# A change to a kernel

A Trainium2 kernel in Tile. Each change is traced through the code before it is run; then its result is given, and at the end why.

## The inputs

From the reference program:

~~~python
D_MODEL = 2048
BATCH = 1
SEQ = 256
DEPTH = 1
MIX_WIDTH = D_MODEL
ATTN_WIDTH = MIX_WIDTH // 2
CONV_WIDTH = MIX_WIDTH - ATTN_WIDTH
HEAD_DIM = 128
N_HEADS = ATTN_WIDTH // HEAD_DIM
CONV_GROUP = 128
N_CONV_GROUPS = CONV_WIDTH // CONV_GROUP
CONV_K = 3
IN_WIDTH = 3 * ATTN_WIDTH + 3 * CONV_WIDTH
MOBA_BLOCK = 256
MOBA_TOPK = 3
Q_CHUNK = 32
D_FF = 5632
FFN_CONV_K = 3
EPS = 1e-6
NEG_INF = -1e30
kernel_name = "hybrid_moba_shortconv_convffn_block"
_drawn_inputs = setup_inputs
def setup_inputs(seed: int = 0) -> dict:
    key = jax.random.key(seed)
    ks = jax.random.split(key, 20)
    f32 = jnp.float32
    nrm = lambda k, shape, s: jax.random.normal(k, shape, f32) * s
    gain = lambda k, shape: 1.0 + 0.02 * jax.random.normal(k, shape, f32)
    return {
        "x": jax.random.normal(ks[0], (BATCH, SEQ, D_MODEL), f32),
        "c": jax.random.normal(ks[1], (BATCH, D_MODEL), f32),
        "w_ada": nrm(ks[2], (DEPTH, D_MODEL, 6 * D_MODEL), 0.5 * D_MODEL ** -0.5),
        "b_ada": nrm(ks[3], (DEPTH, 6 * D_MODEL), 0.02),
        "norm1_g": gain(ks[4], (DEPTH, D_MODEL)),
        "w_in": nrm(ks[5], (DEPTH, D_MODEL, IN_WIDTH), D_MODEL ** -0.5),
        "q_norm_g": gain(ks[6], (DEPTH, HEAD_DIM)),
        "k_norm_g": gain(ks[7], (DEPTH, HEAD_DIM)),
        "conv_w": nrm(ks[8], (DEPTH, CONV_K, CONV_WIDTH), CONV_K ** -0.5),
        "conv_b": nrm(ks[9], (DEPTH, CONV_WIDTH), 0.02),
        "attn_out_g": gain(ks[10], (DEPTH, ATTN_WIDTH)),
        "conv_out_g": gain(ks[11], (DEPTH, CONV_WIDTH)),
        "w_out": nrm(ks[12], (DEPTH, MIX_WIDTH, D_MODEL), MIX_WIDTH ** -0.5),
        "norm2_g": gain(ks[13], (DEPTH, D_MODEL)),
        "w_ffn_up": nrm(ks[14], (DEPTH, D_MODEL, 2 * D_FF), D_MODEL ** -0.5),
        "ffn_conv_w": nrm(ks[15], (DEPTH, FFN_CONV_K, 2 * D_FF), FFN_CONV_K ** -0.5),
        "ffn_conv_b": nrm(ks[16], (DEPTH, 2 * D_FF), 0.02),
        "w_ffn_down": nrm(ks[17], (DEPTH, D_FF, D_MODEL), D_FF ** -0.5),
    }
def setup_inputs(seed=0):
    import zlib
    import numpy as np
    out = dict(_drawn_inputs(seed))
    spreads = {}
    factors = {'norm1_g': 7.366,
     'q_norm_g': 8.0,
     'k_norm_g': 8.0,
     'conv_b': 8.0,
     'attn_out_g': 8.0,
     'conv_out_g': 8.0,
     'norm2_g': 8.0,
     'ffn_conv_b': 8.0}
    for name, (base, spread) in spreads.items():
        noise = np.random.default_rng([zlib.crc32(name.encode()), seed]).standard_normal(out[name].shape)
        drawn = base * np.exp(spread * noise) if base else spread * noise
        out[name] = __import__('jax').numpy.asarray(drawn.astype(out[name].dtype))
    for name, factor in factors.items():
        out[name] = (out[name] * factor).astype(out[name].dtype)
    return out
~~~

## The kernel

This version passes the check below.

~~~python
from contextlib import ExitStack
import concourse.bass as bass
import concourse.tile as tile
from concourse import mybir
from concourse.masks import make_identity
from concourse._compat import with_exitstack
F32 = mybir.dt.float32
F32R = mybir.dt.float32r
AF = mybir.ActivationFunctionType
ALU = mybir.AluOpType
AX = mybir.AxisListType
P = 128
D = 2048
S = 256
NK = D // P
ATT = 1024
HD = 128
NH = 8
DFF = 5632
EPS = 1e-6
SCALE = HD ** -0.5
NEG = -1e30
SH1, SC1, G1, SH2, SC2, G2 = range(6)
CFG = {'ada': [[3, 12, 512, False, 51, 12], [3, 0, 512, True, 58, 2], [2, 0, 1024, False, 24, 17],
         [0, 4, 512, True, 5, 6], [2, 8, 1024, False, 28, 20], [1, 8, 1024, False, 7, 15], [4, 4, 512, True, 38, 9],
         [5, 0, 1024, False, 86, 25], [4, 8, 512, False, 46, 13], [0, 2, 256, False, 0, 7], [1, 2, 256, True, 0, 6],
         [4, 0, 512, True, 49, 1], [1, 4, 512, False, 2, 6], [0, 8, 512, True, 11, 8], [3, 4, 512, True, 36, 8],
         [0, 12, 512, False, 15, 9], [4, 12, 512, False, 60, 10], [5, 8, 1024, False, 107, 10]],
 'bufs': [43, 10, 5, 3, 2],
 'turns': [['k', 0, 2], ['c', 0, 2], ['g', 0, 2], ['x', 0, 2], ['v', 0, 2], ['q', 0, 2], ['v', 2, 4], ['x', 2, 4],
           ['k', 2, 4], ['q', 2, 4], ['c', 2, 4], ['g', 2, 4], ['g0', 4, 8], ['x0', 4, 8], ['k0', 4, 8],
           ['v1', 4, 8], ['x1', 4, 8], ['g1', 4, 8], ['q1', 4, 8], ['c1', 4, 8], ['q0', 4, 8], ['v0', 4, 8],
           ['k1', 4, 8], ['c0', 4, 8], ['k0', 8, 16], ['q0', 8, 16], ['q1', 8, 16], ['v0', 8, 16], ['k1', 8, 16],
           ['c0', 8, 16], ['v1', 8, 16], ['x0', 8, 16], ['g0', 8, 16], ['c1', 8, 16], ['x1', 8, 16],
           ['g1', 8, 16]],
 'fill': [[3, 8]],
 'fill_at': [0, 3, 1],
 'tr3': 1,
 'split': [4, 8],
 'segs': [8, 5, 5, 4],
 'heads': [1, 4, 4, 2, 0, 4, 3, 0],
 'head_steps': [1, 1, 2, 3, 4],
 'conv': [[1, 2, 2, 5, 4, 6, 7, 8], [2, 3, 3, 3, 2, 3, 2, 6]],
 'qk': [[2, 6], [0, 7]],
 'norms': [50, 55],
 'x1': 54,
 'fcols': 3,
 'hold': [3, 2, 0],
 'evac': [4, 0, 0],
 'sq': [4, 6, 0],
 'tr': [5, 6, 1],
 'part': 0,
 'up': [[1, 3], [1, 3], [0, 0], [2, 2]],
 'gate': [-21, -14, -2, -11],
 'cls': {'add': 2,
         'h2_rest': 0,
         'att_n': 1,
         'qk_norm': 0,
         'out_norm': 0,
         'cols': -1,
         'conv_q': 1,
         'att_q': 0,
         'up_gate': 2,
         'hold_a': 0,
         'spread': 2,
         'conv_m': 2,
         'ffn_cols': 2,
         'h_chunks': -1,
         'evac_a': -1,
         'evac_down': 1,
         'conv_p': -1,
         'up_conv': 2,
         'att_p': 2,
         'ss_part': 2,
         'up_sum': 0,
         'sq_out': 1,
         'att_s': -1,
         'tr_out': 1,
         'evac': 1,
         'qk_stat': 0,
         'load_x': 0,
         'att_t': 1,
         'att_o': 2,
         'gate_down': 2,
         'conv_g': 0,
         'conv_c': 2,
         'evac_in': 0,
         'qk_root': 0,
         'evac_out': 1},
 'la': 2,
 'h_act': True,
 'h_lag': 1,
 'hi_late': [2, 3, 4, 5, 6, 7, 8, 10, 12, 15, 18, 19, 27, 31, 42, 44, 49, 50, 52, 53, 54, 56, 57, 63, 67, 70, 71,
             75, 76, 78, 80, 82, 86, 89, 90, 92, 93, 95, 96, 98, 100, 107, 108, 109, 110, 113, 115, 117, 118, 119,
             120, 123, 126, 128, 129, 130, 133, 135, 136, 137, 138, 140, 143, 146, 147, 148, 154, 155, 158, 159,
             162, 164, 166, 167, 171, 172, 174, 175, 176, 177, 178, 179, 180, 182, 184, 185, 189, 190, 194, 196]}
@with_exitstack
def tile_block(
    ctx: ExitStack,
    tc: tile.TileContext,
    x, c, w_ada, b_ada, norm1_g, w_in, q_norm_g, k_norm_g, conv_w, conv_b,
    attn_out_g, conv_out_g, w_out, norm2_g, w_up, fcw, fcb, w_down, out,
):
    nc = tc.nc
    mm = nc.tensor.matmul
    act = nc.scalar.activation
    V = nc.vector
    const = ctx.enter_context(tc.tile_pool(name="const", bufs=1))
    sb = ctx.enter_context(tc.tile_pool(name="sb", bufs=1))
    ps = ctx.enter_context(tc.tile_pool(name="ps", bufs=1, space=bass.MemoryType.PSUM))
    ctx.enter_context(tc.manual_schedule())
    def bank(name):
        return ps.tile([P, 512], F32, tag="b", bufs=8, name=name)
    def t2k(name, dt=F32):
        return sb.tile([P, 512], dt, tag="t2k", bufs=N_T2K, name=name)
    def t1k(name, dt=F32):
        return sb.tile([P, 256], dt, tag="t1k", bufs=N_T1K, name=name)
    def small(n, name):
        return sb.tile([P, n], F32, tag="small", bufs=16, name=name, padded_shape=[P, 32])
    def t4k(name):
        return sb.tile([P, 1024], F32, tag="t4k", bufs=N_T4K, name=name)
    N_T2K, N_T1K, N_RAW, N_HL, N_T4K = CFG["bufs"]
    def rows(name, srcs):
        n = sum(r for _, r in srcs)
        t = const.tile([n, P], F32, name=name)
        at = 0
        for src, r in srcs:
            nc.scalar.dma_start(t[at:at + r, :], src)
            at += r
        return t, n
    def by_p(v):
        return v.rearrange("(r p) -> r p", p=P)
    vc, _ = rows("vc", [(by_p(c[0]), 16)])
    vb, nb = rows("vb", [(by_p(norm1_g[0]), 16), (by_p(b_ada[0]), 96)])
    ident = const.tile([P, P], F32, name="ident")
    make_identity(nc, ident)
    ones = const.tile([P, P], F32, name="ones")
    nc.vector.memset(ones, 1.0)
    c32 = const.tile([P, P], F32, name="c32")
    nc.vector.memset(c32, 1.0 / 32.0)
    mask = const.tile([P, 384], F32, name="mask")
    nc.gpsimd.memset(mask, 0.0)
    for a in (0, 256):
        nc.gpsimd.affine_select(out=mask[:, a:a + 128], in_=mask[:, a:a + 128],
                                compare_op=ALU.is_ge, fill=NEG, base=0,
                                pattern=[[-1, 128]], channel_multiplier=1)
    def to_cols(v, n, name):
        p = bank("pv_" + name)
        nc.tensor.transpose(p[:, :n], v[:n, :], ident[:n, :n])
        t = const.tile([P, n], F32, name=name)
        V.tensor_copy(t, p[:, :n])
        return t
    def rsqrt_a(ss, n, scale):
        m, t = small(n, "rsm"), small(n, "rst")
        V.tensor_scalar(m, ss, scale, EPS, op0=ALU.mult, op1=ALU.add)
        act(t, m, AF.Sqrt)
        return m, t
    def rsqrt_b(r, m, t):
        V.reciprocal(out=r, in_=t)
        V.scalar_tensor_tensor(out=t, in0=r, scalar=-0.5, in1=r, op0=ALU.mult, op1=ALU.mult)
        V.tensor_tensor(out=t, in0=t, in1=m, op=ALU.mult)
        V.scalar_tensor_tensor(out=r, in0=t, scalar=1.5, in1=r, op0=ALU.add, op1=ALU.mult)
    def rsqrt(r, ss, n, scale):
        rsqrt_b(r, *rsqrt_a(ss, n, scale))
    pending, ready = [], []
    def want(issue):
        pending.append(issue)
    def load_next():
        if pending:
            t = sb.tile([P, 4, 512], F32, tag="raw", bufs=N_RAW, name="raw")
            pending.pop(0)(t)
            ready.append(t)
    def take():
        t = ready.pop(0)
        return t
    def w_load(w, k0, nk, cols):
        def issue(t):
            if len(cols) == 1:
                a, n = cols[0]
                nc.sync.dma_start(
                    t[:, :nk, :n], w[0, k0 * P:(k0 + nk) * P, a:a + n].rearrange("(k p) f -> p k f", p=P))
            else:
                at = 0
                for a, n in cols:
                    nc.sync.dma_start(
                        t[:, :nk, at:at + n],
                        w[0, k0 * P:(k0 + nk) * P, a:a + n].rearrange("(k p) f -> p k f", p=P))
                    at += n
        return issue
    splits, halfway = [], []
    def split_hi(nk):
        t = take()
        hi = sb.tile([P, 4, 512], F32R, tag="hi", bufs=N_HL, name="hi")
        act(hi[:, :nk], t[:, :nk], AF.Copy)
        halfway.append((t, hi, nk))
    def split_lo():
        t, hi, nk = halfway.pop(0)
        lo = sb.tile([P, 4, 512], F32R, tag="lo", bufs=N_HL, name="lo")
        V.tensor_tensor(out=lo[:, :nk], in0=t[:, :nk], in1=hi[:, :nk].bitcast(F32), op=ALU.subtract)
        splits.append((hi, lo))
        load_next()
    csil = const.tile([P, NK], F32, name="csil")
    crep = const.tile([P, NK, 32], F32, name="crep")
    A1 = const.tile([P, NK], F32, name="A1")
    B1 = const.tile([P, NK], F32, name="B1")
    A2 = const.tile([P, NK], F32, name="A2")
    B2 = const.tile([P, NK], F32, name="B2")
    class Ada:
        def __init__(self, part, c0, n, pe):
            self.part, self.c0, self.n, self.pe = part, c0, n, pe
            self.rows = 2048 // n
            self.tiles = NK // self.rows
            self.nch = n // P
            self.acc = None
        def want(self, r):
            a = self.part * D + self.c0 * P
            k0 = r * self.rows
            def issue(t):
                nc.sync.dma_start(self.view(t), w_ada[0, k0 * P:(k0 + self.rows) * P, a:a + self.n]
                                  .rearrange("(k p) f -> p k f", p=P))
            return issue
        def view(self, t):
            return t.rearrange("p a b -> p (a b)").rearrange("p (k f) -> p k f", f=self.n)
        def consume(self, r):
            t = self.view(take())
            if r == self.tiles - 1 and self.gate():
                a = self.part * D + self.c0 * P
                self.bias = []
                for i in range(0, self.n, 512):
                    b = t2k(f"gb{self.part}_{self.c0}")
                    nc.sync.dma_start(b[0:1, :], b_ada[0:1, a + i:a + i + 512])
                    self.bias.append(b)
            if r == 0:
                what = f"ada{self.part}_{self.c0}"
                self.acc = (bank(what) if self.pe else t4k(what) if self.n > 512 else t2k(what))[:, :self.n]
            for j in range(self.rows):
                i = self.rows * r + j
                if self.pe:
                    q = 32 * (j % 4)
                    mm(self.acc[q:q + 32, :], crep[:, i, :], t[:, j, :],
                       start=(r == 0 and j < 4), stop=(r == self.tiles - 1 and j >= self.rows - 4),
                       tile_position=(0, q))
                elif i == 0:
                    V.tensor_scalar(self.acc, t[:, j, :], csil[:, i:i + 1], None, op0=ALU.mult)
                else:
                    V.scalar_tensor_tensor(out=self.acc, in0=t[:, j, :], scalar=csil[:, i:i + 1],
                                           in1=self.acc, op0=ALU.mult, op1=ALU.add)
            load_next()
        def gate(self):
            return self.part in (G1, G2)
        def evac(self):
            if self.pe:
                ev = t2k(f"adae{self.part}_{self.c0}")[:, :self.n]
                act(ev, self.acc, AF.Copy)
                self.acc = ev
            if self.gate():
                for i, b in enumerate(self.bias):
                    a = self.acc[0:1, i * 512:(i + 1) * 512]
                    V.scalar_tensor_tensor(out=a, in0=b[0:1, :], scalar=32.0 if self.pe else 1.0, in1=a,
                                           op0=ALU.mult, op1=ALU.add)
        def cols(self):
            m = self.nch
            z = small(8, "adaz")[:, :m]
            for h in range(0, m, 4):
                n = min(4, m - h)
                p = bank(f"adac{self.part}_{self.c0}")
                for k in range(n):
                    nc.tensor.transpose(p[:, k * P:(k + 1) * P], self.acc[:, (h + k) * P:(h + k + 1) * P], ident)
                if self.pe:
                    V.tensor_reduce(out=z[:, h:h + n],
                                    in_=p[:, :n * P].rearrange("p (k j r) -> p k j r", j=4, r=32)[:, :, :, 0],
                                    axis=AX.X, op=ALU.add)
                else:
                    for k in range(n):
                        act(self.acc[:, (h + k) * P:(h + k + 1) * P], p[:, k * P:(k + 1) * P], AF.Copy,
                            accum_out=z[:, h + k:h + k + 1])
            done.update((self.part, self.c0 + k) for k in range(m))
            b = bcol[:, self.part * NK + self.c0:self.part * NK + self.c0 + m]
            s = slice(self.c0, self.c0 + m)
            if self.part in (SH1, SH2):
                V.tensor_tensor(out=(B1 if self.part == SH1 else B2)[:, s], in0=z, in1=b, op=ALU.add)
            else:
                A, g = (A1, g1n) if self.part == SC1 else (A2, gain["n2"])
                V.scalar_tensor_tensor(out=z, in0=z, scalar=1.0, in1=b, op0=ALU.add, op1=ALU.add)
                V.tensor_tensor(out=A[:, s], in0=z, in1=g[:, s], op=ALU.mult)
        def spread(self):
            for i in range(0, self.n, 512):
                p = bank(f"adab{self.part}_{self.c0}")
                a = self.acc[:, i:i + 512]
                mm(p, c32 if self.pe else ones, a, start=True, stop=True)
                act(a, p, AF.Copy)
                gB[self.part, self.c0 // 4 + i // 512] = a
    gB = {}
    slots, tasks, extra = [], {}, {}
    def at(i, f, *a):
        tasks.setdefault(i, []).append((CFG["cls"].get(f.__name__, 0), f, a))
    done = set()
    now = [0]
    hT = {}
    pacc = {}
    mainp = {}
    QK = ["q0", "k0", "v0", "q1", "k1", "v1"]
    CV = ["c0", "x0", "g0", "c1", "x1", "g1"]
    COL = {"q0": 0, "q1": 1, "k0": 2, "k1": 3, "v0": 4, "v1": 5, "g0": 6, "g1": 7, "c0": 8, "c1": 9,
           "x0": 10, "x1": 11}
    def halves(v):
        return v[:, :256], v[:, 256:]
    def mm_tok(key, hi, lo, kts, nk, first, last, by_t=False):
        if first:
            mainp[key] = [bank(f"m{key}{t}") for t in range(2)]
        order = [(k, t) for t in range(2) for k in range(nk)] if by_t else [(k, t) for k in range(nk) for t in range(2)]
        for k, t in order:
            o = mainp[key][t]
            a, b = (v[:, t * P:(t + 1) * P] for v in kts[k])
            mm(o, a, hi[:, k], start=(first and k == 0), stop=False)
            mm(o, a, lo[:, k], start=False, stop=False)
            mm(o, b, hi[:, k], start=False, stop=(last and k == nk - 1))
    def evac_in(f):
        if in_last.get(f) == now[0]:
            done.add(f)
        for t in range(2):
            p = mainp[f][t]
            if (f, t) not in pacc:
                pacc[f, t] = t2k(f"pa_{f}{t}")
                act(pacc[f, t], p, AF.Copy)
            else:
                V.tensor_tensor(out=pacc[f, t], in0=p, in1=pacc[f, t], op=ALU.add)
    in_last = {}
    def pair_load(k, f):
        def issue(t):
            nc.sync.dma_start(t.rearrange("p (k h) f -> p k (h f)", k=2),
                              w_in[0, k * P:(k + 2) * P, COL[f] * 512:COL[f] * 512 + 1024]
                              .rearrange("(k p) f -> p k f", p=P))
        return issue
    turns, upto = [], {}
    for f, ka, kb in CFG["turns"]:
        fs, step = ((f,), 4) if f in COL else ((f + "0", f + "1"), 2)
        for g in fs:
            assert upto.get(g, 0) == ka
            upto[g] = kb
        turns += [(fs, k) for k in range(ka, kb, step)]
    assert len(upto) == 12 and set(upto.values()) == {16}
    uses = {}
    for i, (fs, _) in enumerate(turns):
        for f in fs:
            uses.setdefault(f, []).append(i)
    for i, (fs, k) in enumerate(turns):
        def near(f, d):
            u = uses[f]
            n = u.index(i) + d
            return 0 <= n < len(u) and abs(u[n] - i) <= 2
        def go(hi, lo, fs=fs, k=k, new=[not near(f, -1) for f in fs], end=[not near(f, 1) for f in fs]):
            m = 4 // len(fs)
            for h, f in enumerate(fs):
                mm_tok(f, hi[:, h::len(fs)], lo[:, h::len(fs)], [halves(hT[k + j]) for j in range(m)], m, new[h], end[h])
        slots.append((pair_load(k, fs[0]) if len(fs) == 2 else w_load(w_in, k, 4, [(COL[fs[0]] * 512, 512)]), 4, go))
        for f in fs:
            if not near(f, 1):
                at(len(slots), evac_in, f)
            if i == uses[f][-1]:
                in_last[f] = len(slots)
    N_IN = len(slots)
    mixT = {}
    x1, x1T = {}, {}
    ss2 = const.tile([P, 4, 2], F32, name="ss2")
    rAC = {}
    def load_x():
        for t in range(2):
            for f in range(4):
                x1[t, f] = t2k(f"x1_{t}{f}")
                nc.sync.dma_start(x1[t, f], x[0, t * P:(t + 1) * P, f * 512:(f + 1) * 512])
    def evac_a(f):
        done.add("ea")
        for t in range(2):
            y = t2k(f"y{f}{t}")
            V.scalar_tensor_tensor(out=y, in0=mainp["A", f][t], scalar=rAC["A"][:, t:t + 1], in1=gB[G1, f],
                                   op0=ALU.mult, op1=ALU.mult)
            V.tensor_tensor(out=x1[t, f], in0=y, in1=x1[t, f], op=ALU.add)
    def evac_c(f):
        assert "ea" in done and "part" in done
        done.add(f"ev{f}")
        for t in range(2):
            y = t2k(f"z{f}{t}")
            V.scalar_tensor_tensor(out=y, in0=mainp["C", f][t], scalar=rAC["C"][:, t:t + 1], in1=gB[G1, f],
                                   op0=ALU.mult, op1=ALU.mult)
            V.tensor_tensor(out=x1[t, f], in0=y, in1=x1[t, f], op=ALU.add)
    ya = {}
    def hold_a(f):
        assert ("A", f) in done
        for t in range(2):
            ya[t, f] = t2k(f"y{f}{t}")
            act(ya[t, f], mainp["A", f][t], AF.Copy, scale=rAC["A"][:, t:t + 1])
    def evac_out(f):
        assert ("C", f) in done
        done.add(f"ev{f}")
        for t in range(2):
            y = ya[t, f]
            V.scalar_tensor_tensor(out=y, in0=mainp["C", f][t], scalar=rAC["C"][:, t:t + 1], in1=y,
                                   op0=ALU.mult, op1=ALU.add)
            V.tensor_tensor(out=y, in0=y, in1=gB[G1, f], op=ALU.mult)
            V.tensor_tensor(out=x1[t, f], in0=y, in1=x1[t, f], op=ALU.add)
    def sq_out(f):
        assert f"ev{f}" in done
        done.add(f"sq{f}")
        for t in range(2):
            act(t2k("x1s"), x1[t, f], AF.Square, accum_out=ss2[:, f, t:t + 1])
    def tr_out(f):
        assert f"ev{f}" in done
        done.add(f"tr{f}")
        for h in range(2):
            p = bank(f"x1t{f}{h}")
            for k in range(2):
                for t in range(2):
                    nc.tensor.transpose(p[:, k * 256 + t * P:k * 256 + (t + 1) * P],
                                        x1[t, f][:, (2 * h + k) * P:(2 * h + k + 1) * P], ident)
            x1T[f * 2 + h] = t2k(f"x1T{f}{h}")
            act(x1T[f * 2 + h], p, AF.Copy)
    def ss_part():
        assert {"sq0", "sq1", "sq2"} <= done
        done.add("part")
        V.tensor_reduce(out=ss2[:, 3], in_=ss2[:, :3].rearrange("p f t -> p t f"), axis=AX.X, op=ALU.add)
        V.tensor_scalar(ss2[:, 3], ss2[:, 3], 1.0 / D, EPS, op0=ALU.mult, op1=ALU.add)
        act(small(2, "pre"), ss2[:, 3], AF.Sqrt)
    seq = [(g, part, k) for part, k0 in (("A", 0), ("C", 8)) for k in (k0, k0 + 4) for g in (0, 1)]
    seq += [(g, part, k) for g in (2, 3) for part, k0 in (("A", 0), ("C", 8)) for k in (k0, k0 + 4)]
    for n, (f, part, k) in enumerate(seq):
        def go(hi, lo, part=part, f=f, k=k, tf=n == len(seq) - 1):
            mm_tok((part, f), hi, lo, [halves(mixT[k + j]) for j in range(4)], 4, k % 8 == 0, k % 8 == 4, tf)
            if k % 8 == 4:
                done.add((part, f))
        slots.append((w_load(w_out, k, 4, [(f * 512, 512)]), 4, go))
        i = len(slots)
        if f < 3 and k == 4:
            at(i + CFG["hold"][f], hold_a, f)
        elif f < 3 and k == 12:
            at(i + CFG["evac"][f], evac_out, f)
            at(i + CFG["sq"][f], sq_out, f)
            at(i + CFG["tr"][f], tr_out, f)
        elif f == 3 and k == 4:
            at(i, evac_a, f)
            at(i + CFG["part"], ss_part)
    N_OUT = len(slots)
    h2T, gT, zp = {}, {}, {}
    def norm2():
        assert {"tr0", "tr1", "ev3"} <= done
        m, q, r = small(2, "n2m"), small(2, "n2q"), small(2, "n2r")
        for g, i in fill_a:
            g.consume(i)
        for t in range(2):
            act(t2k("x1s"), x1[t, 3], AF.Square, accum_out=q[:, t:t + 1])
        V.scalar_tensor_tensor(out=m, in0=q, scalar=1.0 / D, in1=ss2[:, 3], op0=ALU.mult, op1=ALU.add)
        act(q, m, AF.Sqrt)
        rsqrt_b(r, m, q)
        d = t1k("n2d")
        for t in range(2):
            V.tensor_scalar(d[:, t * P:(t + 1) * P], ident, r[:, t:t + 1], None, op0=ALU.mult)
        p = bank("n2b")
        mm(p[:, :256], ones, d, start=True, stop=True)
        for g, i in fill_b:
            g.consume(i)
        rB.append(t1k("rB"))
        act(rB[0], p[:, :256], AF.Copy)
        h2_chunks(range(cut[0]), p[:, :256])
    rB = []
    def h2_rest(ks):
        h2_chunks(ks, rB[0])
    def h2_chunks(ks, rB):
        assert all((part, c) in done for part in (SC2, SH2) for c in ks)
        ts = {}
        for n in range(len(ks) + 1):
            if n < len(ks):
                k = ks[n]
                xt = x1T[k // 2][:, (k % 2) * 256:(k % 2) * 256 + 256]
                t = ts[k] = t1k("h2f")
                V.scalar_tensor_tensor(out=t, in0=xt, scalar=A2[:, k:k + 1], in1=rB, op0=ALU.mult, op1=ALU.mult)
                h2T[k] = t2k(f"h2_{k}", F32R)
                act(h2T[k][:, :256], t, AF.Identity, bias=B2[:, k:k + 1])
            if n:
                k = ks[n - 1]
                V.scalar_tensor_tensor(out=h2T[k][:, 256:], in0=ts[k], scalar=B2[:, k:k + 1],
                                       in1=h2T[k][:, :256].bitcast(F32), op0=ALU.add, op1=ALU.subtract)
    at(N_OUT, evac_c, 3)
    at(N_OUT + CFG["tr3"], tr_out, 3)
    at(N_OUT, norm2)
    ub, uy = {}, {}
    def up_sum(grp):
        new = grp not in ub
        c = [t2k(f"ub{grp}") for _ in range(2)]
        for ft in range(4):
            act(c[ft // 2][:, (ft % 2) * 256:(ft % 2) * 256 + 256], zp[grp][ft][:, 256:], AF.Copy)
        for ft in range(4):
            d = c[ft // 2][:, (ft % 2) * 256:(ft % 2) * 256 + 256]
            V.tensor_tensor(out=d, in0=zp[grp][ft][:, :256], in1=d, op=ALU.add)
        if new:
            ub[grp] = c
        else:
            for a, b in zip(ub[grp], c):
                V.tensor_tensor(out=a, in0=a, in1=b, op=ALU.add)
        del zp[grp]
    def up_conv(grp):
        uy[grp] = [t2k(f"uy{grp}") for _ in range(2)]
        for w in range(2):
            for j in range(2):
                i = w * 44 + 2 * grp + j
                b, y = (v[w][:, j * 256:(j + 1) * 256] for v in (ub[grp], uy[grp]))
                act(y, b, AF.Identity, bias=fcols[3][:, i:i + 1], scale=fcols[2][:, i:i + 1])
        for w in range(2):
            for j in range(2):
                i = w * 44 + 2 * grp + j
                b, y = (v[w][:, j * 256:(j + 1) * 256] for v in (ub[grp], uy[grp]))
                V.scalar_tensor_tensor(out=y[:, 1:], in0=b[:, :255], scalar=fcols[1][:, i:i + 1], in1=y[:, 1:],
                                       op0=ALU.mult, op1=ALU.add)
                V.scalar_tensor_tensor(out=y[:, 2:], in0=b[:, :254], scalar=fcols[0][:, i:i + 1], in1=y[:, 2:],
                                       op0=ALU.mult, op1=ALU.add)
        del ub[grp]
        act(uy[grp][0], uy[grp][0], AF.Silu)
    def up_gate(grp):
        g, u = uy.pop(grp)
        V.tensor_tensor(out=g, in0=g, in1=u, op=ALU.mult)
        hi, lo = t2k(f"gh{grp}", F32R), t2k(f"gl{grp}", F32R)
        act(hi, g, AF.Copy)
        V.tensor_tensor(out=lo, in0=g, in1=hi.bitcast(F32), op=ALU.subtract)
        for j in range(2):
            gT[2 * grp + j] = (hi[:, j * 256:(j + 1) * 256], lo[:, j * 256:(j + 1) * 256])
    dacc = {}
    def evac_down(seg, f):
        assert seg < len(SEGS) - 1 or f"gd{f}" in done
        done.add(f"ed{seg}{f}")
        for t in range(2):
            p = mainp["D", seg, f][t]
            if seg == 0:
                dacc[t, f] = t2k(f"da{t}{f}")
                act(dacc[t, f], p, AF.Copy)
            elif seg < len(SEGS) - 1:
                V.tensor_tensor(out=dacc[t, f], in0=p, in1=dacc[t, f], op=ALU.add)
            else:
                y = t2k(f"d{f}{t}")
                V.tensor_tensor(out=y, in0=p, in1=gB[G2, f], op=ALU.mult)
                V.tensor_tensor(out=y, in0=y, in1=x1[t, f], op=ALU.add)
                nc.sync.dma_start(out[0, t * P:(t + 1) * P, f * 512:(f + 1) * 512], y)
    def gate_down(f):
        assert f"ed{len(SEGS) - 2}{f}" in done
        done.add(f"gd{f}")
        for t in range(2):
            V.tensor_tensor(out=dacc[t, f], in0=dacc[t, f], in1=gB[G2, f], op=ALU.mult)
            V.tensor_tensor(out=x1[t, f], in0=dacc[t, f], in1=x1[t, f], op=ALU.add)
    SEGS, a = [], 0
    for n in CFG["segs"]:
        SEGS.append((a, a + n))
        a += n
    NS, *cut = CFG["split"]
    for seg, (ga, gb_) in enumerate(SEGS):
        turns = [((0, 16), range(ga, gb_))]
        if seg == 0:
            turns = [(ks, range(NS)) for ks in zip([0] + cut, cut + [16])] + [((0, 16), range(NS, gb_))]
        for ks, grps in turns:
            for grp in grps:
                for k in range(ks[0], ks[1], 4):
                    def go(hi, lo, grp=grp, k=k, ks=ks):
                        if k == ks[0]:
                            zp[grp] = [bank(f"z{grp}_{ft}") for ft in range(4)]
                        order = [(j, ft) for ft in range(4) for j in range(4)]
                        if grp == 0:
                            order.sort()
                        def wide(j, ft):
                            mm(zp[grp][ft], hi[:, j, ft * P:(ft + 1) * P], h2T[k + j],
                               start=k + j == ks[0], stop=k + j == ks[1] - 1)
                        def low(j, ft):
                            mm(zp[grp][ft][:, :256], lo[:, j, ft * P:(ft + 1) * P], h2T[k + j][:, :256],
                               start=False, stop=False)
                        for i in range(0, 16, 4):
                            four = order[i:i + 4]
                            early = [e for e in four if k + 4 < ks[1] or k + e[0] == ks[0]]
                            for e in early:
                                wide(*e)
                            for e in four:
                                low(*e)
                            for e in four:
                                if e not in early:
                                    wide(*e)
                    slots.append((w_load(w_up, k, 4, [(grp * 256, 256), (DFF + grp * 256, 256)]), 4, go))
                at(len(slots), up_sum, grp)
                if ks[1] == 16:
                    at(len(slots) + CFG["up"][seg][0], up_conv, grp)
                    at(len(slots) + CFG["up"][seg][1], up_gate, grp)
        ka, kb = 2 * ga, 2 * gb_
        if seg == len(SEGS) - 1:
            for f in range(4):
                at(len(slots) + CFG["gate"][f], gate_down, f)
        if seg == 1:
            UP_3 = len(slots)
        cuts = {18: (4, 4, 4, 3, 3), 16: (4, 4, 4, 4), 14: (4, 4, 3, 3), 12: (4, 4, 4), 10: (4, 3, 3), 8: (3, 3, 2), 6: (2, 2, 2)}[kb - ka]
        parts = []
        for f in range(0, 4, 2):
            k = ka
            for n in cuts:
                parts += [(f, k, n), (f + 1, k, n)]
                k += n
        for f, k, n in parts:
            def go(hi, lo, seg=seg, f=f, k=k, n=n, ka=ka, kb=kb):
                last = k + n == kb
                mm_tok(("D", seg, f), hi, lo, [gT[k + j] for j in range(n)], n, k == ka, last,
                       last and seg == len(SEGS) - 1)
            slots.append((w_load(w_down, k, n, [(f * 512, 512)]), n, go))
            if k + n == kb:
                at(len(slots), evac_down, seg, f)
    ready_at = {}
    def spread_loads(g, a, span):
        for r in range(g.tiles):
            s = a + r * span // g.tiles
            extra.setdefault(s, []).append((g, r))
        at(s + 1, g.evac)
        at(s + 2, g.spread if g.gate() else g.cols)
        ready_at.update({(g.part, g.c0 + k): s + 2 for k in range(g.nch)})
    ada_init = [Ada(SC1, 0, 256, True), Ada(SH1, 0, 256, True)]
    def h_chunks(ks):
        assert all((part, k) in done for k in ks for part in (SC1, SH1))
        ts = {}
        for n in range(len(ks) + 1):
            if n < len(ks):
                k = ks[n]
                xt = xnT[k // 2][:, (k % 2) * 256:(k % 2) * 256 + 256]
                t = ts[k] = t1k("hf")
                if CFG["h_act"]:
                    act(t, xt, AF.Identity, scale=A1[:, k:k + 1], bias=B1[:, k:k + 1])
                else:
                    V.tensor_scalar(t, xt, A1[:, k:k + 1], B1[:, k:k + 1], op0=ALU.mult, op1=ALU.add)
                hT[k] = t2k(f"h{k}", F32R)
                act(hT[k][:, :256], t, AF.Copy)
            if n:
                k = ks[n - 1]
                V.tensor_tensor(out=hT[k][:, 256:], in0=ts[k], in1=hT[k][:, :256].bitcast(F32), op=ALU.subtract)
    fill = []
    for part, c0 in CFG["fill"]:
        g = Ada(part, c0, 512, True)
        fill += [(g, r) for r in range(g.tiles)]
    n0, n1, n2 = CFG["fill_at"]
    extra.setdefault(N_OUT - 1, []).extend(fill[:n0])
    fill_a, fill_b = fill[n0:n0 + n1], fill[n0 + n1:n0 + n1 + n2]
    for i, (g, r) in enumerate(fill):
        if i >= n0 + n1 + n2:
            extra.setdefault(N_OUT + (i - n0 - n1 - n2) // 2, []).append((g, r))
        if r == g.tiles - 1:
            a = N_OUT + 1 + max(0, (i - n0 - n1 - n2) // 2)
            at(a, g.evac)
            at(a + 1, g.cols)
            ready_at.update({(g.part, g.c0 + k): a + 1 for k in range(4)})
    for part, c0, n, pe, a, span in CFG["ada"]:
        spread_loads(Ada(part, c0, n, pe), a, span)
    by_slot = {}
    for k in range(2, NK):
        by_slot.setdefault(max(ready_at[SC1, k], ready_at[SH1, k]) + CFG["h_lag"], []).append(k)
    for i, ks in by_slot.items():
        at(i, h_chunks, ks)
    for k in range(cut[0], NK, 4):
        at(max(N_OUT + 1, *(ready_at[part, k + j] + 1 for part in (SC2, SH2) for j in range(4))),
           h2_rest, range(k, k + 4))
    ssq = const.tile([P, 32], F32, name="ssq")
    rqk = const.tile([P, 32], F32, name="rqk")
    ssA = const.tile([P, 2], F32, name="ssA")
    def col(which, t, h):
        return (h // 4) * 16 + (0 if which == "q" else 8) + t * 4 + h % 4
    def qk_stat(f):
        which, half = f[0], int(f[1])
        done.add(f + "s")
        assert f in done
        for t in range(2):
            y = t2k("sqj")
            for j in range(4):
                i = col(which, t, 4 * half + j)
                act(y[:, j * P:(j + 1) * P], pacc[f, t][:, j * P:(j + 1) * P], AF.Square,
                    accum_out=ssq[:, i:i + 1])
    def qk_rs(half):
        return ssq[:, 16 * half:16 * half + 16], rqk[:, 16 * half:16 * half + 16]
    rs = {}
    def qk_root(half):
        assert f"q{half}s" in done and f"k{half}s" in done
        rs[half] = rsqrt_a(qk_rs(half)[0], 16, 1.0 / HD)
    def qk_norm(half):
        rsqrt_b(qk_rs(half)[1], *rs[half])
        done.add(f"qk{half}")
        i = col("q", 0, 4 * half)
        V.tensor_scalar(rqk[:, i:i + 8], rqk[:, i:i + 8], SCALE, None, op0=ALU.mult)
        for t in range(2):
            i = col("k", t, 4 * half)
            p3 = pacc[f"k{half}", t].rearrange("p (h d) -> p h d", d=HD)
            V.tensor_tensor(out=p3, in0=p3, in1=rqk[:, i:i + 4].unsqueeze(2).to_broadcast([P, 4, HD]),
                            op=ALU.mult)
    att = {}
    ssC = const.tile([P, 2], F32, name="ssC")
    def att_t(h):
        assert f"qk{h // 4}" in done
        p = bank(f"at{h}")
        for i, w in enumerate("qk"):
            for t in range(2):
                nc.tensor.transpose(p[:, i * 256 + t * P:i * 256 + (t + 1) * P],
                                    pacc[f"{w}{h // 4}", t][:, (h % 4) * P:(h % 4 + 1) * P], ident)
        qT, kT = t1k("qT"), t1k("kT")
        act(qT, p[:, :256], AF.Copy, scale=gain["q"])
        act(kT, p[:, 256:], AF.Copy, scale=gain["k"])
        att[h] = [qT, kT]
    def att_s(h):
        qT, kT = att[h]
        p = bank(f"as{h}")
        mm(p[:, :128], qT[:, :128], kT[:, :128], start=True, stop=True)
        mm(p[:, 128:384], qT[:, 128:], kT, start=True, stop=True)
        s = t2k("s")[:, :384]
        V.tensor_tensor(out=s, in0=p[:, :384], in1=mask, op=ALU.add)
        m, z = small(2, "m"), small(2, "z")
        V.reduce_max(out=m[:, 0:1], in_=s[:, :128], axis=AX.X)
        V.reduce_max(out=m[:, 1:2], in_=s[:, 128:], axis=AX.X)
        i, j = (col("q", t, h) for t in range(2))
        V.scalar_tensor_tensor(out=m, in0=m, scalar=-1.0, in1=rqk[:, i:j + 1:j - i], op0=ALU.mult, op1=ALU.mult)
        act(s[:, :128], s[:, :128], AF.Exp, bias=m[:, 0:1], scale=rqk[:, i:i + 1], accum_out=z[:, 0:1])
        act(s[:, 128:], s[:, 128:], AF.Exp, bias=m[:, 1:2], scale=rqk[:, j:j + 1], accum_out=z[:, 1:2])
        att[h] = s, z
    def att_n(h):
        s, z = att[h]
        r = small(2, "r")
        V.reciprocal(out=r, in_=z)
        act(s[:, :128], s[:, :128], AF.Copy, scale=r[:, 0:1])
        act(s[:, 128:], s[:, 128:], AF.Copy, scale=r[:, 1:2])
        att[h] = s
    def att_p(h):
        s = att[h]
        p = bank(f"ap{h}")
        for j in range(3):
            nc.tensor.transpose(p[:, j * P:(j + 1) * P], s[:, j * P:(j + 1) * P], ident)
        pt = t2k("pt")[:, :384]
        act(pt, p[:, :384], AF.Copy)
        att[h] = pt
    def mix_tile(k, src, gcol):
        mixT[k] = t2k(f"mix{k}", F32R)
        q, y = t1k("sq"), t1k("my")
        act(y, src, AF.Copy, scale=gcol)
        act(mixT[k][:, :256], y, AF.Copy)
        act(q, src, AF.Square)
        V.tensor_tensor(out=mixT[k][:, 256:], in0=y, in1=mixT[k][:, :256].bitcast(F32), op=ALU.subtract)
        return q
    def att_o(h):
        assert f"v{h // 4}" in done
        pt = att[h]
        p = bank(f"ao{h}")
        v = [pacc[f"v{h // 4}", t][:, (h % 4) * P:(h % 4 + 1) * P] for t in range(2)]
        mm(p[:, :256], v[0], pt[:, :256], start=True, stop=False)
        mm(p[:, 128:256], v[1], pt[:, 256:], start=False, stop=True)
        att[h] = (p, mix_tile(h, p[:, :256], gain["A"][:, h:h + 1]))
    sums = {}
    def add_square(w, q, first, last):
        if first:
            sums[w] = q
            return
        V.tensor_tensor(out=sums[w], in0=sums[w], in1=q, op=ALU.add)
        if last:
            p = bank("ss" + w)
            for t in range(2):
                mm(p[:, t:t + 1], sums[w][:, t * P:(t + 1) * P], ones[:, 0:1], start=True, stop=True)
            V.tensor_copy(ssA if w == "A" else ssC, p[:, :2])
    def att_q(h):
        _, q = att.pop(h)
        done.add(f"ss{h}")
        add_square("A", q, len([1 for g in range(8) if f"ss{g}" in done]) == 1,
                   all(f"ss{g}" in done for g in range(8)))
    def out_norm(w, s):
        assert all(f"ss{h}" in done for h in range(8)) if w == "A" else {"cq0", "cq1"} <= done
        r = const.tile([P, 2], F32, name="r" + w)
        rsqrt(r, s, 2, 1.0 / ATT)
        rAC[w] = r
    for half in range(2):
        for w in "qk":
            at(in_last[f"{w}{half}"], qk_stat, f"{w}{half}")
        i = max(in_last[f"{w}{half}"] for w in "qk")
        at(i + CFG["qk"][half][0], qk_root, half)
        at(i + CFG["qk"][half][1], qk_norm, half)
        n = i + CFG["qk"][half][1]
        for j in range(4):
            h = 4 * half + j
            for i, f in zip([0] + CFG["head_steps"], (att_t, att_s, att_n, att_p, att_o, att_q)):
                at(n + CFG["heads"][h] + i, f, h)
    at(CFG["norms"][0], out_norm, "A", ssA)
    cv, cq = {}, {}
    def conv_p(half):
        assert f"c{half}" in done and f"x{half}" in done
        done.add(f"p{half}")
        for t in range(2):
            a, b = pacc[f"c{half}", t], pacc[f"x{half}", t]
            V.tensor_tensor(out=a, in0=a, in1=b, op=ALU.mult)
    def tr_tok(f, h):
        p = bank(f"tr{f}{h}")
        for k in range(2):
            for t in range(2):
                nc.tensor.transpose(p[:, k * 256 + t * P:k * 256 + (t + 1) * P],
                                    pacc[f, t][:, (2 * h + k) * P:(2 * h + k + 1) * P], ident)
        return p
    def conv_c(half, h):
        assert f"p{half}" in done
        p = t2k("cp")
        act(p, tr_tok(f"c{half}", h), AF.Copy)
        for k in range(2):
            i = 4 * half + 2 * h + k
            s = p[:, k * 256:(k + 1) * 256]
            y = t1k("cv")
            act(y, s, AF.Identity, bias=gain["cb"][:, i:i + 1], scale=gain["cw"][2][:, i:i + 1])
            V.scalar_tensor_tensor(out=y[:, 1:], in0=s[:, :255], scalar=gain["cw"][1][:, i:i + 1], in1=y[:, 1:],
                                   op0=ALU.mult, op1=ALU.add)
            V.scalar_tensor_tensor(out=y[:, 2:], in0=s[:, :254], scalar=gain["cw"][0][:, i:i + 1], in1=y[:, 2:],
                                   op0=ALU.mult, op1=ALU.add)
            cv[i] = y
    def conv_g(half, h):
        assert f"g{half}" in done
        done.add(f"gm{half}{h}")
        p = tr_tok(f"g{half}", h)
        for k in range(2):
            y = cv[4 * half + 2 * h + k]
            V.tensor_tensor(out=y, in0=p[:, k * 256:(k + 1) * 256], in1=y, op=ALU.mult)
    def conv_m(half, h):
        assert f"gm{half}{h}" in done
        for k in range(2):
            i = 4 * half + 2 * h + k
            cq[i] = mix_tile(8 + i, cv.pop(i), gain["C"][:, i:i + 1])
    def conv_q(half):
        done.add(f"cq{half}")
        for j in range(4):
            add_square("C", cq.pop(4 * half + j), half == 0 and j == 0, half == 1 and j == 3)
    for half in range(2):
        xl, gl = max(in_last[f"x{half}"], in_last[f"c{half}"]), in_last[f"g{half}"]
        o = CFG["conv"][half]
        at(xl + o[0], conv_p, half)
        at(xl + o[1], conv_c, half, 0)
        at(xl + o[2], conv_c, half, 1)
        at(gl + o[3], conv_g, half, 0)
        at(gl + o[4], conv_g, half, 1)
        at(gl + o[5], conv_m, half, 0)
        at(gl + o[6], conv_m, half, 1)
        at(gl + o[7], conv_q, half)
    at(CFG["norms"][1], out_norm, "C", ssC)
    at(CFG["x1"], load_x)
    LA = CFG["la"]
    consume = []
    steps = [("a", g, r) for g in ada_init for r in range(g.tiles)]
    consume += steps[:2] + [("w", 0)] + steps[2:] + [("w", 1)]
    for i in range(len(slots)):
        if i == N_OUT:
            consume += [("a", g, r) for g, r in fill_a + fill_b]
        if i + LA < len(slots):
            consume.append(("w", i + LA))
        consume += [("a", g, r) for g, r in extra.get(i, [])]
    for e in consume:
        want(slots[e[1]][0] if e[0] == "w" else e[1].want(e[2]))
    xr = []
    for t in range(2):
        r = sb.tile([P, 4, 512], F32, tag="hi", bufs=N_HL, name="xr").rearrange("p a b -> p (a b)")
        nc.sync.dma_start(r, x[0, t * P:(t + 1) * P, :])
        xr.append(r)
    for _ in range(N_RAW):
        load_next()
    ccol = to_cols(vc, 16, "ccol")
    act(csil, ccol, AF.Silu)
    V.tensor_copy(crep, csil.unsqueeze(2).to_broadcast([P, NK, 32]))
    s2 = small(2, "n1t")
    junk = sb.tile([P, 4, 512], F32, tag="lo", bufs=N_HL, name="j1").rearrange("p a b -> p (a b)")
    for t in range(2):
        act(junk, xr[t], AF.Square, accum_out=s2[:, t:t + 1])
    r1 = small(2, "n1r")
    rsqrt(r1, s2, 2, 1.0 / D)
    for a, b in ((0, 256), (256, 1024), (1024, 2048)):
        for t in range(2):
            V.tensor_scalar(xr[t][:, a:b], xr[t][:, a:b], r1[:, t:t + 1], None, op0=ALU.mult)
    for _, g, r in steps[:2]:
        g.consume(r)
    vbc = to_cols(vb, nb, "vbc")
    g1n, bcol = vbc[:, 0:16], vbc[:, 16:112]
    xnT = {}
    def xn_cols(js):
        for j in js:
            p = bank(f"xn{j}")
            for k in range(2):
                for t in range(2):
                    nc.tensor.transpose(p[:, k * 256 + t * P:k * 256 + (t + 1) * P],
                                        xr[t][:, (2 * j + k) * P:(2 * j + k + 1) * P], ident)
            xnT[j] = t2k(f"xnT{j}")
            act(xnT[j], p, AF.Copy)
    xn_cols([0])
    ada_init[0].evac()
    ada_init[0].cols()
    split_hi(slots[0][1])
    split_lo()
    xn_cols([1, 2])
    ada_init[1].consume(0)
    xn_cols([3, 4, 5])
    ada_init[1].consume(1)
    ada_init[1].evac()
    ada_init[1].cols()
    h_chunks(range(2))
    xn_cols([6, 7])
    split_hi(slots[1][1])
    split_lo()
    v1, n1 = rows("v1", [(by_p(norm2_g[0]), 16), (conv_w[0].rearrange("k (r p) -> (k r) p", p=P), 24),
                         (by_p(conv_b[0]), 8), (by_p(attn_out_g[0]), 8), (by_p(conv_out_g[0]), 8),
                         (q_norm_g, 1), (k_norm_g, 1)])
    vf = [rows(f"vf{k}", [(by_p(src), 88)])[0] for k, src in
          enumerate((fcw[0, 0], fcw[0, 1], fcw[0, 2], fcb[0]))]
    fcols, gain = [], {}
    def ffn_cols():
        v1c = to_cols(v1, n1, "v1c")
        gain.update(n2=v1c[:, 0:16], cw=[v1c[:, 16 + 8 * k:24 + 8 * k] for k in range(3)], cb=v1c[:, 40:48],
                    A=v1c[:, 48:56], C=v1c[:, 56:64], q=v1c[:, 64:65], k=v1c[:, 65:66])
        for k, v in enumerate(vf):
            fcols.append(to_cols(v, 88, f"fc{k}"))
    at(CFG["fcols"], ffn_cols)
    for i in range(len(slots)):
        more = i + LA < len(slots)
        hi_late = i == N_OUT or i in CFG["hi_late"]
        if more and not hi_late:
            split_hi(slots[i + LA][1])
        now[0] = i
        todo = sorted(tasks.pop(i, []), key=lambda e: e[0])
        for c, f, a in todo:
            if c < 2:
                f(*a)
        if more and hi_late:
            split_hi(slots[i + LA][1])
        if more:
            split_lo()
        for c, f, a in todo:
            if c == 2:
                f(*a)
        hi, lo = splits.pop(0)
        slots[i][2](hi, lo)
        for g, r in extra.get(i, []):
            g.consume(r)
    for i in sorted(tasks):
        for _, f, a in sorted(tasks[i], key=lambda e: e[0]):
            f(*a)
_INS = ['x', 'c', 'w_ada', 'b_ada', 'norm1_g', 'w_in', 'q_norm_g', 'k_norm_g', 'conv_w', 'conv_b',
        'attn_out_g', 'conv_out_g', 'w_out', 'norm2_g', 'w_ffn_up', 'ffn_conv_w', 'ffn_conv_b',
        'w_ffn_down']
_OUTS = [((1, 256, 2048), 'float32')]
def kernel(**inputs):
    import numpy as _np
    import concourse.bacc as _bacc
    import concourse.tile as _tile
    from concourse import mybir as _mybir
    from concourse.bass_utils import run_bass_kernel_spmd as _run
    nc = _bacc.Bacc("TRN2", target_bir_lowering=False, num_devices=1)
    arrays, args = {}, []
    for name in _INS:
        a = _np.ascontiguousarray(inputs[name])
        arrays[f"in_{name}_dram"] = a
        args.append(nc.dram_tensor(f"in_{name}_dram", a.shape, _mybir.dt.from_np(a.dtype), kind="ExternalInput").ap())
    for i, (shape, dtype) in enumerate(_OUTS):
        dt = _mybir.dt.from_np(_np.dtype(dtype))
        args.append(nc.dram_tensor(f"out_{i}_dram", shape, dt, kind="ExternalOutput").ap())
    with _tile.TileContext(nc) as tc:
        tile_block(tc, *args)
    r = _run(nc, [arrays], core_ids=[0])
    got = tuple(r.results[0][f"out_{i}_dram"] for i in range(len(_OUTS)))
    return got[0]
~~~

## The check

Each version is built for the chip and then run in the instruction-level simulator with its race detector on. The run must end, and the outputs must be finite and agree with the reference within bounds. A version can fail by a data race, a semaphore race, a deadlock, NaN or inf, wrong values, a read of memory that it has not written, or a refusal by the build. The simulator fills memory that was never written with NaN and refuses most reads of bytes that still belong to an earlier tile. Tile gives a tile its slot at its first write; tiles of one tag take their slots in the order in which the code first writes them, while other ready work may be reordered; a deadlock over slots is found when the kernel is built. The race detector takes semaphore waits and drains, with what follows from them, as order. Queue order serves between TensorE's matmuls and transposes, except in the row-tile case below; on another engine it does not order a compute instruction's write after an earlier compute instruction's read, whatever the distance. It also counts as data races, when nothing orders them, two engines on one PSUM bank and 32-partition quadrant, reads included; two matmuls from different row tiles of one tiling mode into one bank and quadrant; and two Pool instructions in which different Q7 cores both read or both write the same 16 partitions, the cores being counted from each operand's start partition. A wait on an engine's compute instruction covers its earlier compute instructions. Most reads of SBUF or PSUM bytes last written under another tensor's name are refused, padding included.

## Change 1, to the kernel above

~~~diff
--- before.py
+++ after.py
@@ -34,6 +34,8 @@
            ['c0', 8, 16], ['v1', 8, 16], ['x0', 8, 16], ['g0', 8, 16], ['c1', 8, 16], ['x1', 8, 16],
            ['g1', 8, 16]],
  'fill': [[3, 8]],
+ 'seed': 0,
+ 'reach': 4,
  'fill_at': [0, 3, 1],
  'tr3': 1,
  'split': [4, 8],
@@ -85,6 +87,7 @@
          'conv_g': 0,
          'conv_c': 2,
          'evac_in': 0,
+         'seed': 0,
          'qk_root': 0,
          'evac_out': 1},
  'la': 2,
@@ -109,8 +112,15 @@
     sb = ctx.enter_context(tc.tile_pool(name="sb", bufs=1))
     ps = ctx.enter_context(tc.tile_pool(name="ps", bufs=1, space=bass.MemoryType.PSUM))
     ctx.enter_context(tc.manual_schedule())
-    def bank(name):
-        return ps.tile([P, 512], F32, tag="b", bufs=8, name=name)
+    free, whole = list(range(8)), [False] * 8
+    def bank(name, seeded=False, fills=False):
+        first = free[:CFG["reach"]]
+        i = next((j for j in (free if seeded else first) if whole[j] == (seeded or fills)), first[0])
+        assert whole[i] or not seeded
+        free.remove(i)
+        free.append(i)
+        whole[i] = fills
+        return ps.tile([P, 512], F32, tag=f"b{i}", bufs=1, name=name)
     def t2k(name, dt=F32):
         return sb.tile([P, 512], dt, tag="t2k", bufs=N_T2K, name=name)
     def t1k(name, dt=F32):
@@ -307,7 +317,7 @@
         return v[:, :256], v[:, 256:]
     def mm_tok(key, hi, lo, kts, nk, first, last, by_t=False):
         if first:
-            mainp[key] = [bank(f"m{key}{t}") for t in range(2)]
+            mainp[key] = [bank(f"m{key}{t}", fills=True) for t in range(2)]
         order = [(k, t) for t in range(2) for k in range(nk)] if by_t else [(k, t) for k in range(nk) for t in range(2)]
         for k, t in order:
             o = mainp[key][t]
@@ -322,9 +332,11 @@
             p = mainp[f][t]
             if (f, t) not in pacc:
                 pacc[f, t] = t2k(f"pa_{f}{t}")
-                act(pacc[f, t], p, AF.Copy)
-            else:
-                V.tensor_tensor(out=pacc[f, t], in0=p, in1=pacc[f, t], op=ALU.add)
+            act(pacc[f, t], p, AF.Copy)
+    def seed(f):
+        mainp[f] = [bank(f"m{f}{t}", seeded=True, fills=True) for t in range(2)]
+        for t in range(2):
+            act(mainp[f][t], pacc[f, t], AF.Copy)
     in_last = {}
     def pair_load(k, f):
         def issue(t):
@@ -349,7 +361,7 @@
             u = uses[f]
             n = u.index(i) + d
             return 0 <= n < len(u) and abs(u[n] - i) <= 2
-        def go(hi, lo, fs=fs, k=k, new=[not near(f, -1) for f in fs], end=[not near(f, 1) for f in fs]):
+        def go(hi, lo, fs=fs, k=k, new=[uses[f][0] == i for f in fs], end=[not near(f, 1) for f in fs]):
             m = 4 // len(fs)
             for h, f in enumerate(fs):
                 mm_tok(f, hi[:, h::len(fs)], lo[:, h::len(fs)], [halves(hT[k + j]) for j in range(m)], m, new[h], end[h])
@@ -357,6 +369,8 @@
         for f in fs:
             if not near(f, 1):
                 at(len(slots), evac_in, f)
+            if not near(f, -1) and uses[f][0] != i:
+                at(i + CFG["seed"], seed, f)
             if i == uses[f][-1]:
                 in_last[f] = len(slots)
     N_IN = len(slots)
@@ -558,7 +572,7 @@
                 for k in range(ks[0], ks[1], 4):
                     def go(hi, lo, grp=grp, k=k, ks=ks):
                         if k == ks[0]:
-                            zp[grp] = [bank(f"z{grp}_{ft}") for ft in range(4)]
+                            zp[grp] = [bank(f"z{grp}_{ft}", fills=True) for ft in range(4)]
                         order = [(j, ft) for ft in range(4) for j in range(4)]
                         if grp == 0:
                             order.sort()
~~~

### Trace

1. The diff, hunk by hunk.
 - `CFG` gains `'seed': 0` and `'reach': 4`; `cls` gains `'seed': 0`.
 - `bank()` drops one tag `"b"` with `bufs=8` for eight tags `b0`..`b7` with `bufs=1`, picked by a Python list `free` and flags `whole`.
 - `mm_tok` asks for its two banks with `fills=True`.
 - `evac_in` always copies PSUM to `pacc`; the add is gone. New `seed(f)` writes `pacc` into two fresh banks by ScalarE.
 - `go` passes `new` true only on the first use of a feature.
 - `seed` is scheduled at turn `i` for a feature that returns after a gap.
 - `zp` banks are taken with `fills=True`.

2. Is a seeded sum numerically sound? `seed` puts `pacc` in a bank, then `mm(o, a, hi[:, k], start=(first and k == 0), ...)` runs with `first` false, so every matmul adds where the written bit is set. The Trainium skill's PSUM page says ScalarE writes leave the bits alone and that a matmul adds onto engine data only where an earlier matmul left the bit set. `assert whole[i] or not seeded` demands a bank whose last holder was allocated with `fills=True`; such holders write all 128 partitions and 512 columns after a `start`. A non-filling holder sets `whole[i] = fills`, that is False. The bits are therefore set, and the add is right.

3. Is the sum counted twice? `act(pacc[f, t], p, AF.Copy)` overwrites `pacc` with seed plus new products, where the old code added. The seed reads `pacc` before those matmuls. For `x0`, turns 3, 7, 13, 38, 39: evacuated at 4, seeded at 7, evacuated at 8, seeded at 13. One count each. `seed` is class 0 at slot `i`, run before `slots[i][2]`, so `mainp[f]` is the new pair. That closes.

4. Operand legality: ScalarE writes fp32 to PSUM, a 4-byte dtype, [128, 512] in one 2 KiB bank. Eight tags of one bank each are eight banks in all, the same space as before. SBUF is unchanged.

5. The remaining question: can `bank()` hand out a bank whose holder is still in use? Before, a new tile took whichever of eight slots was free. Now it is bound to one index, and with `bufs=1` its first write waits for the release of that index's last holder. The list is in order of last allocation, but the `whole` test lets it skip entries, so the list position says nothing about the holder being finished. The trips are run by hand.

6. Preamble. Non-filling takes: `ccol` 1, `ada1_0` accumulator 1, `vbc` 1, `xn_cols([0])` 1, `cols` 1, `xn` 1 and 2, the second accumulator 1, `xn` 3 to 5, `cols` 1, `xn` 6 and 7. That is 14, all with `whole` False, a plain rotation. After it `free = [6,7,0,1,2,3,4,5]`.

7. Slot 0, turn `(k0, k1)`: nothing is whole among the first four, so `first[0]` each time: 6, 7, 0, 1. Now `free = [2,3,4,5,6,7,0,1]`, whole {6,7,0,1}. Then the extra list: `[1, 2, 256, True, 0, 6]` has rows 8, tiles 2, loads at slots 0 and 0 + 6//2 = 3. Its `consume(0)` takes a non-filling bank: 2. `free = [3,4,5,6,7,0,1,2]`. Bank 2 now holds the accumulator of `ada1_2`, with matmuls due at slot 3 and `evac` at slot 4.

8. Slot 1, turn `(c0, c1)`, after `evac_in` of `k0`, `k1`: a filling take prefers whole banks among four. From [3,4,5,6] it takes 6, then 7, then 0, then 1. `free = [3,4,5,2,6,7,0,1]`. Banks 3, 4, 5 were skipped, so bank 2 has moved up to fourth place without four newer banks being used in its stead.

9. Slot 2, turn `(g0, g1)`: the first four are [3,4,5,2], none whole, so 3 is taken; then from [4,5,2,6] bank 6; then 7; then 0. `free = [4,5,2,1,3,6,7,0]`, whole {6,7,0,1,3}. The loads of `[1, 4, 512, False, 2, 6]` take no PSUM.

10. Slot 3. `at(CFG["fcols"], ffn_cols)` with 3, class 2, runs before `slots[3][2]` and before the extra list. It calls `to_cols` five times, each with `bank("pv_" + name)`, non-filling. First: [4,5,2,1], bank 4; `free = [5,2,1,3,6,7,0,4]`. Second: bank 5; `free = [2,1,3,6,7,0,4,5]`. Third, `fc1`: the first not whole among [2,1,3,6] is bank 2.

11. Does a line free bank 2 beforehand? Its holder is `ada1_2`. The later accesses are `for g, r in extra.get(i, []): g.consume(r)` at the end of slot 3, and `act(ev, self.acc, AF.Copy)` in `evac` at slot 4. Both stand after `nc.tensor.transpose(p[:, :n], v[:n, :], ident[:n, :n])` of `fc1` in the code. The transpose cannot get tag `b2` until the tile is released; the release needs the slot 3 matmuls and the slot 4 copy; those matmuls stand behind the transpose on the same TensorE queue. The TensorE page of the Trainium skill says matmuls start and complete in program order, and a transpose is one of them.

12. Could reordering rescue it? No data link runs from `fc1` to the `ada1_2` matmuls, so a scheduler free to move them forward would break the cycle. The kernel enters `tc.manual_schedule()`, whose name points to instructions kept in the written order. In that order the wait is circular, and it is found at build.

13. Other places, briefly. A seeded take searches all eight entries, so it has no reach limit at all, and a bank still accumulating, such as `v0` between turns 4 and 6, is excluded by nothing but its place in the list. Slot 3's case is met first. The assert is not threatened there, since filled banks exist from slot 0. Races are unlikely: Tile orders the ScalarE seed before the matmuls on the same tile.

14. Weighing: the arithmetic and written bits of the seeding hold. The allocator binds `fc1` to bank 2 while `ada1_2` is half accumulated, and in written order neither can proceed. The forecast is a deadlock over a PSUM slot, reported while the kernel is built; the one doubt is how strictly the order is kept.

Verdict before the run: it deadlocks (chance of passing: 14 in 100).

### Result

The version deadlocked.

~~~text
DeadlockException: Deadlock detected!
Tile pv_fc1_464 (needed by I-465, InstMatmult from kernel.py::159) is waiting for a slot of tag 'b2' of pool 'ps' (bufs=1); all of that tag's slots are held by ada1_2_340.
Tile raw_512 (needed by I-513, InstDMACopy from kernel.py::229) is waiting for a slot of tag 'raw' (without tag= or offset=, a tile's tag is its name) of pool 'sb' (bufs=5); all of that tag's slots are held by raw_349, raw_363, raw_405, raw_440, raw_454.
If the tiles on a line above must be live at the same time, raise bufs= for their tag or give some of them another tag.
  line 968, in kernel: with _tile.TileContext(nc) as tc:
~~~

## Trying a fix

Step 11 found it: `pv_fc1_464` is `fc1`, waiting for `b2`; `ada1_2_340` holds it; the `raw` line likely follows. `bank()` must skip banks awaiting read-out. `ada0_4`, starting at slot 5 with all eight held, starts at 6, ending at 9 as before.

~~~diff
--- before.py
+++ after.py
@@ -23,5 +23,5 @@
 SH1, SC1, G1, SH2, SC2, G2 = range(6)
 CFG = {'ada': [[3, 12, 512, False, 51, 12], [3, 0, 512, True, 58, 2], [2, 0, 1024, False, 24, 17],
-         [0, 4, 512, True, 5, 6], [2, 8, 1024, False, 28, 20], [1, 8, 1024, False, 7, 15], [4, 4, 512, True, 38, 9],
+         [0, 4, 512, True, 6, 4], [2, 8, 1024, False, 28, 20], [1, 8, 1024, False, 7, 15], [4, 4, 512, True, 38, 9],
          [5, 0, 1024, False, 86, 25], [4, 8, 512, False, 46, 13], [0, 2, 256, False, 0, 7], [1, 2, 256, True, 0, 6],
          [4, 0, 512, True, 49, 1], [1, 4, 512, False, 2, 6], [0, 8, 512, True, 11, 8], [3, 4, 512, True, 36, 8],
@@ -113,12 +113,18 @@
     ps = ctx.enter_context(tc.tile_pool(name="ps", bufs=1, space=bass.MemoryType.PSUM))
     ctx.enter_context(tc.manual_schedule())
-    free, whole = list(range(8)), [False] * 8
-    def bank(name, seeded=False, fills=False):
-        first = free[:CFG["reach"]]
-        i = next((j for j in (free if seeded else first) if whole[j] == (seeded or fills)), first[0])
+    free, whole, held = list(range(8)), [False] * 8, {}
+    def drop(key):
+        for t in range(2):
+            del held[f"m{key}{t}"]
+    def bank(name, seeded=False, fills=False, keep=False):
+        idle = [j for j in free if j not in held.values()]
+        first = idle[:CFG["reach"]]
+        i = next((j for j in (idle if seeded else first) if whole[j] == (seeded or fills)), first[0])
         assert whole[i] or not seeded
         free.remove(i)
         free.append(i)
         whole[i] = fills
+        if fills or keep:
+            held[name] = i
         return ps.tile([P, 512], F32, tag=f"b{i}", bufs=1, name=name)
     def t2k(name, dt=F32):
@@ -243,5 +249,5 @@
             if r == 0:
                 what = f"ada{self.part}_{self.c0}"
-                self.acc = (bank(what) if self.pe else t4k(what) if self.n > 512 else t2k(what))[:, :self.n]
+                self.acc = (bank(what, keep=True) if self.pe else t4k(what) if self.n > 512 else t2k(what))[:, :self.n]
             for j in range(self.rows):
                 i = self.rows * r + j
@@ -263,4 +269,5 @@
                 ev = t2k(f"adae{self.part}_{self.c0}")[:, :self.n]
                 act(ev, self.acc, AF.Copy)
+                del held[f"ada{self.part}_{self.c0}"]
                 self.acc = ev
             if self.gate():
@@ -327,4 +334,5 @@
             mm(o, b, hi[:, k], start=False, stop=(last and k == nk - 1))
     def evac_in(f):
+        drop(f)
         if in_last.get(f) == now[0]:
             done.add(f)
@@ -386,4 +394,5 @@
     def evac_a(f):
         done.add("ea")
+        drop(("A", f))
         for t in range(2):
             y = t2k(f"y{f}{t}")
@@ -393,4 +402,5 @@
     def evac_c(f):
         assert "ea" in done and "part" in done
+        drop(("C", f))
         done.add(f"ev{f}")
         for t in range(2):
@@ -402,4 +412,5 @@
     def hold_a(f):
         assert ("A", f) in done
+        drop(("A", f))
         for t in range(2):
             ya[t, f] = t2k(f"y{f}{t}")
@@ -407,4 +418,5 @@
     def evac_out(f):
         assert ("C", f) in done
+        drop(("C", f))
         done.add(f"ev{f}")
         for t in range(2):
@@ -512,4 +524,6 @@
                 V.tensor_tensor(out=a, in0=a, in1=b, op=ALU.add)
         del zp[grp]
+        for ft in range(4):
+            del held[f"z{grp}_{ft}"]
     def up_conv(grp):
         uy[grp] = [t2k(f"uy{grp}") for _ in range(2)]
@@ -541,4 +555,5 @@
         assert seg < len(SEGS) - 1 or f"gd{f}" in done
         done.add(f"ed{seg}{f}")
+        drop(("D", seg, f))
         for t in range(2):
             p = mainp["D", seg, f][t]
~~~

Every bank handed out has its last holder's accesses written earlier, so no wait over `b0`..`b7` points forward. The count reaches eight at slots 5 and 53, and the next take follows `evac_in` or `hold_a`. Each seed follows the `evac_in` of the preceding turn, which frees enough whole banks for the assert. What remains is a miscounted holder, or the simulator's treatment of written bits across tiles. Chance of passing: 79 in 100.

The patched version stopped with an error in the simulator.

~~~text
RuntimeError: I-711: start=False matmul into mx00_697 outside an open accumulation group in that PSUM bank (none started, already stopped, or the data belongs to another group): missing start=True?
~~~

### A second try, on top of the first

The slot fault is gone: the build finished and the simulator stopped at a later fault. The message names `mx00_697`, the bank of key `x0`, `t` 0, which `seed` took at slot 7. There `act(mainp[f][t], pacc[f, t], AF.Copy)` writes the seed, and `new` being false, `mm_tok` begins with `start=False`. A ScalarE copy opens no group, so the simulator refuses the first matmul; the copy line set this off. The Trainium skill's PSUM page says a nonzero seed belongs on the PE, as an identity matmul that starts the group. `seed` is the one place to mend, since all twelve features return through it. Setting `start=True` in `mm_tok` would overwrite the seed.

~~~diff
--- before.py
+++ after.py
@@ -345,5 +345,5 @@
         mainp[f] = [bank(f"m{f}{t}", seeded=True, fills=True) for t in range(2)]
         for t in range(2):
-            act(mainp[f][t], pacc[f, t], AF.Copy)
+            mm(mainp[f][t], ident, pacc[f, t], start=True, stop=False)
     in_last = {}
     def pair_load(k, f):
~~~

`ident` transposed times `pacc` is `pacc`, in fp32 over all 512 columns, so the group opens with the partial sum and later matmuls add to it until `stop`. Banks and their holders stay as they were. Every wait still points to earlier code: the previous read-out and the copy into `pacc`. The new risk is an fp32 matmul opening a group of float32r ones, or a later fault this one hid. Chance of passing: 80 in 100.

The patched version passed the check.

The pass confirms, in the simulator and not on a chip, that skipping held banks with `ada0_4` begun later, and opening each seed's group on TensorE, cures both faults; the `ada0_4` move was not tested alone. Given up are the ScalarE seed and the start of `ada0_4` in slot 5, beside the `q` turn. `seeded`, its `whole` test and its assert are now unneeded for the written bits, since a start clears old ones; a version without them was not run.

## Why change 1 failed

The deciding rule is Tile's, seen in the code and the first message: a tile gets its slot at its first write, and only after the holder's release. With `tag="b", bufs=8` any released bank served the next tile, which protected these lines before the change.

The second rule is the simulator's, read from its message: a matmul with `start=False`, issued as this kernel issues it, needs an open accumulation group in its bank. Before the change every stretch of turns opened its own group, because `new` was true after a gap, and VectorE did the add into `pacc`. The change made `new` false there and left the opening to a ScalarE copy, which opens none. By the PSUM page's rule for written bits, the sum of the first patched version might still come out right on a chip; an identity matmul with `start=True` does not depend on bits that an earlier tile left.

On a chip. The build stops while the instructions are being ordered, so no program exists and nothing reaches a chip.

The trace in hindsight. Step 10 decided the build, with step 11 closing the cycle; both hold on a recount.

Step 2 is false in "such holders write all 128 partitions and 512 columns after a `start`": in the changed version `seed` also allocates with `fills=True`, and its matmuls have no start, relying on bits already set. Its close, "the add is right", weighed the bits alone; the simulator also asks for an open group and refused the first seeded matmul. Step 14 repeats that close.

Step 8 gives a false reason for bank 2's place: 6, 7, 0 and 1 were taken after it and stand behind it, and a plain rotation would also have put it fourth after four takes. Its list is right.

Step 12 rested on a guess, the name `manual_schedule`; the result settles that no reordering rescued the build. Step 13 gave a weak ground for the assert, since a later non-filling take can clear a flag. In the patched version the assert held because each `seed` follows the `evac_in` of the turn before it.

To carry over. When a pool tag with several buffers is split into single-buffer tags chosen by a Python list, replay the choices and check that no remaining access of an index's last holder comes behind the new tile's first write, by data or by the order that the schedule keeps. When a nonzero sum is seeded in PSUM, check also that a TensorE instruction with a start opens its accumulation group; adding the earlier sum after the read-out, as the kernel did before the change, is the other way that the PSUM page gives.
